# A change to a kernel

A Trainium2 kernel in Tile. Each change is traced through the code before it is run; then its result is given, and at the end why.

## The inputs

From the reference program:

~~~python
D_MODEL = 1024
BATCH = 1
SEQ = 2048
DEPTH = 1
DEC_BATCH = 1
DEC_SEQ = 64
PAST_LEN = 1024
CHUNK = 64
D_MIX = D_MODEL
HEAD_DIM = 64
D_ATTN = D_MIX // 2
D_CMLP = D_MIX - D_ATTN
N_HEADS = D_ATTN // HEAD_DIM
N_KV_HEADS = 2
GQA_GROUP = N_HEADS // N_KV_HEADS
D_KV = N_KV_HEADS * HEAD_DIM
WINDOW = 128
N_PREV_CHUNKS = WINDOW // CHUNK
ROPE_DIM = HEAD_DIM // 4
ROPE_THETA = 500000.0
CMLP_BLOCK = 128
CMLP_GROUP_DIM = 64
CMLP_GROUPS = D_CMLP // CMLP_GROUP_DIM
D_IN = D_ATTN + 2 * D_KV + 2 * D_CMLP
D_FF = ((-(-8 * D_MODEL // 3) + 255) // 256) * 256
ALPHA = (2 * DEPTH) ** 0.25
BETA = (8 * DEPTH) ** -0.25
LN_EPS = 1e-5
NEG_INF = -1e30
kernel_name = "hybrid_swa_sink_chunk_gmlp_stream_step"
_first_inputs = setup_inputs
_narrow_inputs = setup_inputs
~~~

The reference program's inputs, by name, type and shape:

~~~text
x_prompt: float32 [1, 2048, 1024]
x_sample: float32 [1, 64, 1024]
cache_win_k: float32 [1, 1, 128, 2, 64]
cache_win_v: float32 [1, 1, 128, 2, 64]
w_in: float32 [1, 1024, 1792]
ln_v_g: float32 [1, 512]
ln_v_b: float32 [1, 512]
attn_sinks: float32 [1, 8]
w_spatial: float32 [1, 8, 128, 128]
b_spatial: float32 [1, 8, 128]
norm_attn_g: float32 [1, 512]
norm_cmlp_g: float32 [1, 512]
w_out: float32 [1, 1024, 1024]
ln1_g: float32 [1, 1024]
ln1_b: float32 [1, 1024]
w_gate_up: float32 [1, 1024, 5632]
w_down: float32 [1, 2816, 1024]
ln2_g: float32 [1, 1024]
ln2_b: float32 [1, 1024]
~~~

## The kernel

This version passes the check below.

~~~python
from contextlib import ExitStack
import concourse.bass as bass
import concourse.tile as tile
from concourse import mybir
from concourse._compat import with_exitstack
from concourse.masks import make_identity
F32 = mybir.dt.float32
F32R = mybir.dt.float32r
AF = mybir.ActivationFunctionType
ALU = mybir.AluOpType
AX = mybir.AxisListType
PSUM = bass.MemoryType.PSUM
DRAM = bass.MemoryType.DRAM
P = 128
D = 1024
KD = D // P
NP = 16
NT = 17
SEQ = 2048
DEC = 64
TOK = SEQ + DEC
DFF = 2816
NFF = DFF // P
ALPHA = 2.0 ** 0.25
EPS = 1e-5
GRP = {"A": (0, 512), "B": (512, 256), "C": (768, 512), "D": (1280, 512)}
NB = 4
TB = TOK // NB
NH = TB // 2
PARTS = [[(106 * i, min(106, TB - 106 * i)) for i in range(5)]] * 3 + [
    [(88 * i, 88) for i in range(3)] + [(264, 100), (364, 100), (464, DEC)]]
def rows(t):
    return P if t < NP else DEC
@with_exitstack
def hybrid_step(ctx: ExitStack, tc: tile.TileContext, x_prompt, x_sample, xT_prompt, xT_sample, cache_kT, cache_v, w_in,
                ln_v_g, ln_v_b, sinks, w_spatialT, vecs, w_out, w_gate_up, w_down, ln2_g, ln2_b, rope,
                y_prompt, y_sample, wk_p, wv_p, nk_s, nv_s, nvm_s):
    nc = tc.nc
    ctx.enter_context(tc.manual_schedule())
    x_prompt, x_sample = x_prompt[0], x_sample[0]
    cache_v = cache_v[0, 0]
    w_in, w_out, w_down = w_in[0], w_out[0], w_down[0]
    y_prompt, y_sample = y_prompt[0], y_sample[0]
    def x_rows(t):
        return x_prompt[t * P:(t + 1) * P] if t < NP else x_sample
    const = ctx.enter_context(tc.tile_pool(name="const", bufs=1))
    dram = ctx.enter_context(tc.tile_pool(name="dram", bufs=1, space=DRAM))
    wpool = ExitStack()
    wp = wpool.enter_context(tc.tile_pool(name="wp", bufs=14, side="right"))
    cat_d = [dram.tile([P, KD, P], F32, name=f"cat_d{t}") for t in range(NT)]
    y_d = [dram.tile([P, KD, TB], F32, name=f"y_d{b}") for b in range(NB - 1)]
    h_d = [dram.tile([P, KD, TB], F32, name=f"h_d{b}") for b in range(NB)]
    ident = const.tile([P, P], F32, name="ident")
    make_identity(nc, ident)
    neg_half = const.tile([P, 1], F32, name="neg_half")
    nc.gpsimd.memset(neg_half, -0.5)
    ps1 = ctx.enter_context(tc.tile_pool(name="ps1", bufs=2, space=PSUM))
    rstd_a = const.tile([P, NT], F32, name="rstd_a")
    vecT = const.tile([P, 32], F32, name="vecT")
    def rstd(out, var, m, pool):
        e = pool.tile([P, 1], F32, name="rs_e", tag="rs_e", bufs=4)
        nc.vector.tensor_scalar(e[:m], var, EPS, None, op0=ALU.add)
        nc.gpsimd.tensor_tensor(out=out, in0=e[:m], in1=neg_half[:m], op=ALU.pow)
    m1 = ExitStack()
    mp = m1.enter_context(tc.tile_pool(name="mp", bufs=2))
    def r4(name):
        return mp.tile([P, D], F32, name=name, tag="r4", bufs=4)
    x_t, xT, w_hl = {}, {}, {}
    def load_x(t):
        x_t[t] = r4("x").rearrange("p (k q) -> p k q", q=P)[:, :, :rows(t)]
        src = xT_prompt[t] if t < NP else xT_sample
        for h in range(2):
            nc.sync.dma_start(out=x_t[t][:, 4 * h:4 * h + 4], in_=src[:, 4 * h:4 * h + 4])
    def split(hi, lo, src, on=None):
        nc.scalar.copy(hi, src)
        (on or nc.vector).tensor_tensor(out=lo, in0=src, in1=hi.bitcast(F32), op=ALU.subtract)
    w_raw = {}
    def load_w(g):
        c0, n = GRP[g]
        kk = 2048 // n
        for k0 in range(0, KD, kk):
            st = kk // 2
            big = wp.tile([P, kk, n], F32, name=f"w{g}{k0}r", tag="W") if g != "D" else None
            for j in range(0, kk, st):
                raw = r4("wraw").rearrange("p (k c) -> p k c", c=n) if g == "D" else big[:, j:j + st]
                nc.sync.dma_start(
                    out=raw, in_=w_in[(k0 + j) * P:(k0 + j + st) * P, c0:c0 + n].rearrange("(k p) c -> p k c", p=P))
                w_raw[g, k0 + j] = raw
            if g == "D":
                split_w(g, k0)
    def split_w(g, k0):
        n = GRP[g][1]
        kk = 2048 // n
        st = kk // 2
        hi = wp.tile([P, kk, n], F32R, name=f"w{g}{k0}h", tag="W")
        lo = wp.tile([P, kk, n], F32R, name=f"w{g}{k0}l", tag="W")
        for j in range(0, kk, st):
            split(hi[:, j:j + st], lo[:, j:j + st], w_raw.pop((g, k0 + j)))
            for i in range(st):
                w_hl[g, k0 + j + i] = (hi[:, j + i], lo[:, j + i])
    def xT_half(t, h):
        m = rows(t)
        hi = mp.tile([P, 4, P], F32R, name="xh", tag="xh", bufs=4)
        lo = mp.tile([P, 4, P], F32R, name="xl", tag="xl", bufs=4)
        split(hi[:, :, :m], lo[:, :, :m], x_t[t][:, 4 * h:4 * h + 4], nc.gpsimd if t > 1 else None)
        for j in range(4):
            xT[t, 4 * h + j] = (hi[:, j, :m], lo[:, j, :m])
    def mm3(out, parts):
        n = len(parts)
        for i, ((ah, al), (bh, bl)) in enumerate(parts):
            nc.tensor.matmul(out, ah, bh, start=(i == 0), stop=False)
            nc.tensor.matmul(out, ah, bl, start=False, stop=False)
            nc.tensor.matmul(out, al, bh, start=False, stop=(i == n - 1))
    def proj(t, g):
        n = GRP[g][1]
        pj = ps1.tile([P, 512], F32, name="pj", tag="pj")
        mm3(pj[:rows(t), :n], [(xT[t, k], w_hl[g, k]) for k in range(KD)])
        return pj
    qk_t, vd, uu, vm, kb, qT = {}, {}, {}, {}, {}, {}
    def do_A(t):
        m = rows(t)
        pj = proj(t, "A")
        qk = qk_t[t] = mp.tile([P, 640], F32, name="qk", tag="qk", bufs=2)
        nc.scalar.copy(qk[:m, 0:512].rearrange("p (j g d) -> p g j d", j=4, g=2),
                       pj[:m].rearrange("p (g j d) -> p g j d", g=2, j=4))
    def dup_v(t, src):
        m = rows(t)
        vd[t] = mp.tile([P, 2, 2, 64], F32, name="vd", tag="vd", bufs=3)
        nc.vector.tensor_copy(vd[t][:m], src.rearrange("p (g d) -> p g d", g=2).unsqueeze(2).to_broadcast([m, 2, 2, 64]))
    def key_buf(t):
        if t not in kb:
            kb[t] = mp.tile([P, 2 * P], F32, name="kb", tag="kb", bufs=3)
        return kb[t]
    def do_B(t):
        m = rows(t)
        pj = proj(t, "B")
        qk = qk_t[t]
        nc.scalar.copy(qk[:m, 512:640], pj[:m, 0:128])
        dup_v(t, pj[:m, 128:256])
        xr = qk[:m].rearrange("p (h d) -> p h d", d=64)
        t1 = mp.tile([P, 10, 16], F32, name="rt1", tag="rt1", bufs=1)
        t2 = mp.tile([P, 10, 16], F32, name="rt2", tag="rt2", bufs=1)
        cs = rope_sb[:m, t]
        nc.vector.tensor_tensor(out=t1[:m], in0=xr[:, :, 0:16], in1=cs[:, 0:16].unsqueeze(1).to_broadcast([m, 10, 16]), op=ALU.mult)
        nc.vector.tensor_tensor(out=t2[:m, :, 0:8], in0=xr[:, :, 8:16], in1=cs[:, 16:24].unsqueeze(1).to_broadcast([m, 10, 8]), op=ALU.mult)
        nc.vector.tensor_tensor(out=t2[:m, :, 8:16], in0=xr[:, :, 0:8], in1=cs[:, 24:32].unsqueeze(1).to_broadcast([m, 10, 8]), op=ALU.mult)
        nc.vector.tensor_tensor(out=xr[:, :, 0:16], in0=t1[:m], in1=t2[:m], op=ALU.add)
        if t >= NP - 1:
            ko, vo = (wk_p, wv_p) if t < NP else (nk_s, nv_s)
            nc.gpsimd.dma_start(out=ko[0, 0], in_=qk[:m, 512:640].rearrange("p (g d) -> p g d", g=2))
            nc.gpsimd.dma_start(out=vo[0, 0], in_=vd[t][:m, :, 0, :])
    def qk_T(t):
        m = rows(t)
        qk = qk_t[t]
        pq = ps1.tile([P, 4, P], F32, name="qTp", tag="x", bufs=6)
        for j in range(4):
            nc.tensor.transpose(pq[:, j, :m], qk[:m, j * P:(j + 1) * P], ident[:m, :m])
        q = qT[t] = mp.tile([P, 2, 4, 64], F32, name="qT", tag="qT", bufs=2)
        ne = m // 64
        nc.scalar.copy(q[:, :ne].rearrange("p e j q -> p j e q"), pq[:, :, :m].rearrange("p j (e q) -> p j e q", e=ne))
        pk = ps1.tile([P, P], F32, name="kTp", tag="x", bufs=6)
        nc.tensor.transpose(pk[:, :m], qk[:m, 512:640], ident[:m, :m])
        nc.vector.tensor_copy(key_buf(t)[:, P:P + m], pk[:, :m])
        if t < NP - 1:
            nc.vector.tensor_copy(key_buf(t + 1)[:, 0:P], pk[:, :m])
    def do_C(t):
        m = rows(t)
        pj = proj(t, "C")
        pr = t // 2
        if pr not in uu:
            uu[pr] = mp.tile([P, 2, 512], F32, name="uu", tag="uu", bufs=2)
            vm[pr] = mp.tile([P, 2, 512], F32, name="vm", tag="vm", bufs=1)
        nc.scalar.activation(uu[pr][:m, t % 2], pj[:m], AF.Gelu_apprx_tanh)
    def do_D(t):
        m = rows(t)
        pj = proj(t, "D")
        v = mp.tile([P, 512], F32, name="vr", tag="vr", bufs=3)
        nc.scalar.activation(v[:m], pj[:m], AF.Gelu_apprx_tanh)
        st = mp.tile([P, 6], F32, name="vst", tag="vst", bufs=2)
        nc.vector.bn_stats(st[:m], v[:m])
        mv = mp.tile([P, 2], F32, name="vmv", tag="vmv", bufs=2)
        nc.vector.bn_aggr(mv[:m], st[:m])
        rs = mp.tile([P, 1], F32, name="vrs", tag="vrs", bufs=2)
        rstd(rs[:m], mv[:m, 1:2], m, mp)
        nc.vector.tensor_scalar(v[:m], v[:m], mv[:m, 0:1], rs[:m], op0=ALU.subtract, op1=ALU.mult)
        nc.vector.tensor_tensor(out=v[:m], in0=v[:m], in1=lnv_g[:m], op=ALU.mult)
        nc.vector.tensor_tensor(out=vm[t // 2][:m, t % 2], in0=v[:m], in1=lnv_b[:m], op=ALU.add)
        if t == NP:
            nc.gpsimd.dma_start(out=nvm_s[0, 0].rearrange("t g d -> t (g d)"), in_=vm[t // 2][:m, 0])
    def gate(pr):
        ts_ = [t for t in (2 * pr, 2 * pr + 1) if t < NT]
        m, n = rows(ts_[0]), len(ts_)
        u, v = uu.pop(pr), vm.pop(pr)
        co = u
        for h in range(2):
            pg = ps1.tile([P, 4, 2, 64], F32, name="pg", tag="x", bufs=6)
            for j in range(4):
                g = 4 * h + j
                nc.tensor.matmul(pg[:m, j, :n], wsT[:m, g, :m], v[:m, :n, g * 64:(g + 1) * 64], start=True, stop=True)
            for j in range(4):
                g = 4 * h + j
                nc.vector.scalar_tensor_tensor(
                    out=co[:m, :n, g * 64:(g + 1) * 64], in0=pg[:m, j, :n], scalar=vecT[:m, g:g + 1],
                    in1=u[:m, :n, g * 64:(g + 1) * 64], op0=ALU.add, op1=ALU.mult)
        co_t[pr] = co
        for i, t in enumerate(ts_):
            sq = mp.tile([P, 512], F32, name="sq", tag="vr", bufs=3)
            ss = mp.tile([P, 1], F32, name="css", tag="css", bufs=2)
            nc.scalar.activation(sq[:m], co[:m, i], AF.Square, accum_out=ss[:m])
            nc.vector.tensor_scalar(ss[:m], ss[:m], 1.0 / 512, None, op0=ALU.mult)
            rs = mp.tile([P, 1], F32, name="crs", tag="crs", bufs=2)
            rstd(rs[:m], ss[:m], m, mp)
            nc.vector.tensor_scalar(co[:m, i], co[:m, i], rs[:m], None, op0=ALU.mult)
    def gate_T(t):
        m, i = rows(t), t % 2
        co = co_t[t // 2]
        pc = ps1.tile([P, 4, P], F32, name="pc", tag="x", bufs=6)
        for j in range(4):
            nc.tensor.transpose(pc[:, j, :m], co[:m, i, j * P:(j + 1) * P], ident[:m, :m])
        cc = mp.tile([P, 4, P], F32, name="cc", tag="cat", bufs=3)
        nc.vector.tensor_copy(cc[:, :, :m], pc[:, :, :m])
        nc.gpsimd.dma_start(out=cat_d[t][:, 4:8, :m], in_=cc[:, :, :m])
    co_t = {}
    pe_t, pT_t, ca_t, sqr_t = {}, {}, {}, {}
    def spans(t):
        lo = 0 if t > 0 else P
        return (lo, 192), ((192 if t > 0 else 256, 384) if t < NP else None)
    def attn_S(t, g):
        kq = key_buf(t)
        (e0, e1), odd = spans(t)
        both = ((e0, e1), odd) if odd else ((e0, e1),)
        sl = slice(0, 4) if odd else slice(0, 4, 2)
        ss = {}
        gs = slice(64 * g, 64 * g + 64)
        mx = mp.tile([P, 4], F32, name="mx", tag="mx", bufs=2)
        for p in range(2):
            s_ = ss[p] = ps1.tile([P, 384], F32, name="S", tag="x", bufs=6)
            q = qT[t][gs, :, 2 * p:2 * p + 2, :]
            nc.tensor.matmul(s_[:, e0:e1], q[:, 0].rearrange("p j q -> p (j q)"), kq[gs, e0:e1], start=True, stop=True)
            if odd:
                nc.tensor.matmul(s_[:, odd[0]:384], q[:, 1].rearrange("p j q -> p (j q)"),
                                 kq[gs, odd[0] - 128:256], start=True, stop=True)
            if t > 0 and odd:
                nc.vector.tensor_reduce(out=mx[:, 2 * p:2 * p + 2], in_=s_.rearrange("p (e c) -> p e c", e=2), op=ALU.max, axis=AX.X)
            else:
                for e, sp in enumerate(both):
                    nc.vector.tensor_reduce(out=mx[:, 2 * p + e:2 * p + e + 1], in_=s_[:, sp[0]:sp[1]], op=ALU.max, axis=AX.X)
        nm = mp.tile([P, 4], F32, name="nm", tag="nm", bufs=2)
        dd = mp.tile([P, 4], F32, name="dd", tag="dd", bufs=2)
        nc.vector.scalar_tensor_tensor(out=nm[:, sl], in0=mx[:, sl], scalar=-0.125, in1=nsink[:, g, sl], op0=ALU.mult, op1=ALU.min)
        nc.vector.tensor_tensor(out=dd[:, sl], in0=nm[:, sl], in1=nsink[:, g, sl], op=ALU.subtract)
        es = mp.tile([P, 4], F32, name="es", tag="es", bufs=2)
        den = mp.tile([P, 4], F32, name="den", tag="den", bufs=2)
        pe = mp.tile([P, 2, 384], F32, name="pe", tag="pp", bufs=3)
        nc.scalar.activation(es[:, sl], dd[:, sl], AF.Exp)
        for p in range(2):
            for e, sp in enumerate(both):
                i = 2 * p + e
                nc.scalar.activation(pe[:, p, sp[0]:sp[1]], ss[p][:, sp[0]:sp[1]], AF.Exp, scale=0.125,
                                     bias=nm[:, i:i + 1], accum_out=den[:, i:i + 1])
        nc.vector.tensor_tensor(out=den[:, sl], in0=den[:, sl], in1=es[:, sl], op=ALU.add)
        nc.vector.reciprocal(out=den[:, sl], in_=den[:, sl])
        for p in range(2):
            for e, sp in enumerate(both):
                i = 2 * p + e
                nc.vector.tensor_scalar(pe[:, p, sp[0]:sp[1]], pe[:, p, sp[0]:sp[1]], den[:, i:i + 1], None, op0=ALU.mult)
        pe_t[t, g] = pe
    def attn_T(t, g):
        pe = pe_t.pop((t, g))
        (e0, e1), odd = spans(t)
        mid = (P, 256) if (t > 0 and odd) else (P, 192)
        w = mid[1] - mid[0]
        pt = mp.tile([P, 3, 2, P], F32, name="pT", tag="pp", bufs=3)
        for p in range(2):
            tp = ps1.tile([P, 3, P], F32, name="pTp", tag="x", bufs=6)
            if t > 0:
                nc.tensor.transpose(tp[:, 0], pe[:, p, 0:P], ident)
            nc.tensor.transpose(tp[:w, 1], pe[:, p, mid[0]:mid[1]], ident)
            if odd:
                nc.tensor.transpose(tp[:, 2], pe[:, p, 256:384], ident)
            if t > 0 and odd:
                (nc.vector.tensor_copy if p else nc.scalar.copy)(pt[:, :, p], tp)
            else:
                if t > 0:
                    nc.vector.tensor_copy(pt[:, 0, p], tp[:, 0])
                nc.vector.tensor_copy(pt[:w, 1, p], tp[:w, 1])
                if odd:
                    nc.vector.tensor_copy(pt[:, 2, p], tp[:, 2])
        pT_t[t, g] = pt
    def attn_PV(t, g):
        pt = pT_t.pop((t, g))
        odd = spans(t)[1]
        vt = vd[t][:, g].rearrange("p r d -> p (r d)")
        prev = vd[t - 1 if t < NP else "c"][:, g].rearrange("p r d -> p (r d)") if t > 0 else None
        ne = 2 if odd else 1
        o = [ps1.tile([P, 2, 2, 64], F32, name=f"o{e}", tag="x", bufs=6) for e in range(ne)]
        oe = o[0].rearrange("p a b q -> p (a b q)")
        if t > 0:
            nc.tensor.matmul(oe, prev, pt[:, 0], start=True, stop=False)
        nc.tensor.matmul(oe, vt[0:64], pt[0:64, 1], start=(t == 0), stop=True)
        if odd:
            oo = o[1].rearrange("p a b q -> p (a b q)")
            nc.tensor.matmul(oo, vt, pt[:, 2], start=True, stop=(t == 0))
            if t > 0:
                nc.tensor.matmul(oo, prev[64:P], pt[64:P, 1], start=False, stop=True)
        if g == 0:
            ca_t[t] = mp.tile([P, 4, P], F32, name="ca", tag="cat", bufs=3)
        ca = ca_t[t]
        sq = mp.tile([P, 512], F32, name="osq", tag="vr", bufs=3)
        nq = 256 * ne
        for e in range(ne):
            for hh in range(2):
                hs = slice(64 * hh, 64 * hh + 64)
                nc.vector.tensor_copy(ca[hs, 2 * g:2 * g + 2, 64 * e:64 * e + 64], o[e][hs, :, hh, :])
            nc.scalar.activation(sq[:, 256 * e:256 * e + 256], o[e].rearrange("p a b q -> p (a b q)"), AF.Square)
        sr = mp.tile([P, 2, 64], F32, name="sr", tag="sr", bufs=3)
        nc.vector.tensor_reduce(out=sr[:, :ne], in_=sq[:, :nq].rearrange("p (e h q) -> p e q h", e=ne, h=4), op=ALU.add, axis=AX.X)
        sqr_t[t, g] = sr
    def attn_end(t):
        m = rows(t)
        ca = ca_t.pop(t)
        nc.gpsimd.dma_start(out=cat_d[t][:, 0:4, :m], in_=ca[:, :, :m])
        pr = ps1.tile([P, 2], F32, name="prm", tag="x", bufs=6)
        for g in range(2):
            sr = sqr_t.pop((t, g)).rearrange("p e q -> p (e q)")
            nc.tensor.matmul(pr[:m], sr[:, :m], rms_w, start=(g == 0), stop=(g == 1))
        ms = mp.tile([P, 1], F32, name="ams", tag="ams", bufs=2)
        nc.vector.tensor_copy(ms[:m], pr[:m, 0:1])
        rstd(rstd_a[:m, t:t + 1], ms[:m], m, mp)
    load_x(0)
    load_w("A")
    load_x(1)
    load_w("B")
    rope_sb = mp.tile([P, NT, 32], F32, name="rope_sb", tag="rope", bufs=1)
    nc.scalar.dma_start(out=rope_sb, in_=rope)
    nc.scalar.dma_start(out=vecT, in_=vecs)
    sk = mp.tile([P, 8], F32, name="sk", tag="sk", bufs=1)
    nc.scalar.dma_start(out=sk, in_=sinks[0:1, :].to_broadcast([P, 8]))
    lnv_g = mp.tile([P, 512], F32, name="lnv_g", tag="lnv_g", bufs=1)
    nc.scalar.dma_start(out=lnv_g, in_=ln_v_g[0:1, :].to_broadcast([P, 512]))
    lnv_b = mp.tile([P, 512], F32, name="lnv_b", tag="lnv_b", bufs=1)
    nc.scalar.dma_start(out=lnv_b, in_=ln_v_b[0:1, :].to_broadcast([P, 512]))
    rms_w = mp.tile([P, 2], F32, name="rms_w", tag="rms_w", bufs=1)
    nc.gpsimd.memset(rms_w, 0.5 / 512)
    xT_half(0, 0)
    split_w("A", 0)
    xT_half(0, 1)
    split_w("A", 4)
    do_A(0)
    xT_half(1, 0)
    xT_half(1, 1)
    load_w("C")
    split_w("B", 0)
    do_A(1)
    nsink = mp.tile([P, 2, 4], F32, name="nsink", tag="nsink", bufs=1)
    for r in range(2):
        rs_ = slice(64 * r, 64 * r + 64)
        for e in range(2):
            nc.vector.tensor_scalar(nsink[rs_, :, e::2], sk[rs_].rearrange("a (g p r) -> a g p r", g=2, p=2)[:, :, :, r],
                                    -1.0, None, op0=ALU.mult)
    do_B(0)
    split_w("C", 0)
    do_B(1)
    split_w("C", 4)
    wsT = mp.tile([P, 8, P], F32, name="wsT", tag="wsT", bufs=1)
    nc.sync.dma_start(out=wsT, in_=w_spatialT)
    load_w("D")
    load_x(2)
    load_x(3)
    do_C(0)
    qk_T(0)
    do_C(1)
    qk_T(1)
    attn_S(0, 0)
    attn_S(0, 1)
    nc.vector.memset(wsT[64:P, :, 0:64], 0.0)
    do_D(0)
    attn_T(0, 0)
    attn_T(0, 1)
    do_D(1)
    xT_half(2, 0)
    attn_PV(0, 0)
    xT_half(2, 1)
    attn_PV(0, 1)
    ck_t = [None]
    def cache_tile():
        ck = r4("ck")[:, 0:128]
        nc.sync.dma_start(out=key_buf(NP)[:, 0:P], in_=cache_kT)
        nc.sync.dma_start(out=ck, in_=cache_v.rearrange("t g d -> t (g d)"))
        ck_t[0] = ck
    def cache_v_tile():
        ck = ck_t.pop()
        vd["c"] = mp.tile([P, 2, 2, 64], F32, name="vdc", tag="vd", bufs=3)
        nc.vector.tensor_copy(vd["c"], ck.rearrange("p (g d) -> p g d", g=2).unsqueeze(2).to_broadcast([P, 2, 2, 64]))
    wo, wo_raw = {}, {}
    def load_wo(hf, n):
        for j in range(0, 4, 2):
            raw = r4("woraw").rearrange("p (k c) -> p k c", c=512)
            nc.sync.dma_start(out=raw, in_=w_out[(4 * hf + j) * P:(4 * hf + j + 2) * P, n * 512:(n + 1) * 512]
                              .rearrange("(k p) c -> p k c", p=P))
            wo_raw[hf, n, j] = raw
    def split_wo(hf, n):
        hi = wp.tile([P, 4, 512], F32R, name=f"wo{hf}{n}h", tag="W")
        lo = wp.tile([P, 4, 512], F32R, name=f"wo{hf}{n}l", tag="W")
        for j in range(0, 4, 2):
            raw = wo_raw.pop((hf, n, j))
            for i in range(2):
                gcol = vecT[:, 8 + 4 * hf + j + i:9 + 4 * hf + j + i]
                nc.scalar.activation(hi[:, j + i], raw[:, i], AF.Copy, scale=gcol)
                nc.vector.scalar_tensor_tensor(out=lo[:, j + i], in0=raw[:, i], scalar=gcol,
                                               in1=hi[:, j + i].bitcast(F32), op0=ALU.mult, op1=ALU.subtract)
                wo[n, 4 * hf + j + i] = (hi[:, j + i], lo[:, j + i])
    for t in range(2, NT):
        a = t - 1
        if t + 2 < NT:
            load_x(t + 2)
        if t == NP:
            cache_tile()
        attn_S(a, 0)
        do_A(t)
        attn_S(a, 1)
        if t == NP:
            load_wo(0, 0)
            load_wo(0, 1)
        attn_end(a - 1)
        if t + 1 < NT:
            xT_half(t + 1, 0)
        do_B(t)
        attn_T(a, 0)
        if t % 2 == 0:
            gate(t // 2 - 1)
        do_C(t)
        if t == NP:
            split_wo(0, 0)
            load_wo(1, 0)
        attn_PV(a, 0)
        attn_T(a, 1)
        qk_T(t)
        do_D(t)
        if t + 1 < NT:
            xT_half(t + 1, 1)
        if t % 2 == 0:
            gate_T(t - 2)
            gate_T(t - 1)
        if t == NP:
            split_wo(0, 1)
            load_wo(1, 1)
        attn_PV(a, 1)
    cat_t, xr_t = {}, {}
    def m2_load(t):
        m = rows(t)
        s = wp.tile([P, 2, D], F32, name="catx", tag="W")
        nc.sync.dma_start(out=s[:, 0].rearrange("p (k q) -> p k q", q=P)[:, :, :m], in_=cat_d[t][:, :, :m])
        nc.sync.dma_start(out=s[:m, 1], in_=x_rows(t))
        cat_t[t] = s
    def m2_split(t):
        m = rows(t)
        s = cat_t[t][:, 0].rearrange("p (k q) -> p k q", q=P)
        c = wp.tile([P, 2, KD, P], F32R, name="cathl", tag="W")
        split(c[:, 0, :, :m], c[:, 1, :, :m], s[:, :, :m])
        xr_t[t] = c
    def m2_mm(t):
        m = rows(t)
        c = xr_t.pop(t)
        tt = cat_t[t][:, 1]
        for n in range(2):
            po = [ps1.tile([P, 512], F32, name=f"po{h}", tag="x", bufs=6) for h in range(2)]
            ts_ = tt[:m, n * 512:(n + 1) * 512]
            for h in range(2):
                mm3(po[h][:m], [((c[:, 0, k, :m], c[:, 1, k, :m]), wo[n, k]) for k in range(4 * h, 4 * h + 4)])
            nc.scalar.activation(ts_, ts_, AF.Copy, scale=ALPHA)
            nc.vector.scalar_tensor_tensor(out=ts_, in0=po[0][:m], scalar=rstd_a[:m, t:t + 1], in1=ts_, op0=ALU.mult, op1=ALU.add)
            nc.vector.tensor_tensor(out=ts_, in0=po[1][:m], in1=ts_, op=ALU.add)
    def m2_ln(t):
        m = rows(t)
        tt = cat_t[t][:, 1]
        st = const.tile([P, 2, 6], F32, name="hst", tag="hst", bufs=2)
        for n in range(2):
            nc.vector.bn_stats(st[:m, n], tt[:m, n * 512:(n + 1) * 512])
        mv = const.tile([P, 2], F32, name="hmv", tag="hmv", bufs=2)
        nc.vector.bn_aggr(mv[:m], st[:m])
        rs = const.tile([P, 1], F32, name="hrs", tag="hrs", bufs=2)
        rstd(rs[:m], mv[:m, 1:2], m, const)
        nc.vector.tensor_scalar(tt[:m], tt[:m], mv[:m, 0:1], rs[:m], op0=ALU.subtract, op1=ALU.mult)
    def m2_T(t):
        m = rows(t)
        tt = cat_t[t][:, 1]
        hT = cat_t[t][:, 0].rearrange("p (k q) -> p k q", q=P)
        for h in range(2):
            pt = ps1.tile([P, 4, P], F32, name="hTp", tag="pj")
            for j in range(4):
                k = 4 * h + j
                nc.tensor.transpose(pt[:, j, :m], tt[:m, k * P:(k + 1) * P], ident[:m, :m])
            for j in range(4):
                k = 4 * h + j
                if j % 2:
                    nc.vector.tensor_scalar(hT[:, k, :m], pt[:, j, :m], vecT[:, 16 + k:17 + k], vecT[:, 24 + k:25 + k],
                                            op0=ALU.mult, op1=ALU.add)
                else:
                    nc.scalar.activation(hT[:, k, :m], pt[:, j, :m], AF.Identity, scale=vecT[:, 16 + k:17 + k],
                                         bias=vecT[:, 24 + k:25 + k])
        a = t * P
        while a < t * P + m:
            b, o = divmod(a, TB)
            n = min(TB - o, t * P + m - a)
            nc.scalar.dma_start(out=h_d[b][:, :, o:o + n], in_=hT[:, :, a - t * P:a - t * P + n])
            a += n
        del cat_t[t]
    forms = {}
    def prep_steps(b):
        t = {}
        def load(key, kk, kh, sh):
            t[key, kk] = f1.tile([P, 2, NH], F32, name="hraw", tag="hraw", bufs=4)
            k0 = 4 * kh + 2 * kk
            nc.sync.dma_start(out=t[key, kk], in_=h_d[b][:, k0:k0 + 2, sh * NH:(sh + 1) * NH])
        def sub(out, x, y, kk):
            if (out, kk) not in t:
                t[out, kk] = f1.tile([P, 2, NH], F32, name="hsum", tag="hsum", bufs=2)
            nc.gpsimd.tensor_tensor(out=t[out, kk], in0=t[x, kk], in1=t[y, kk], op=ALU.subtract)
        def put(prod, key, kk):
            if kk == 0:
                forms[b, prod] = f1.tile([P, 2, 4, NH], F32R, name=f"hf{prod}", tag=f"hf{prod}", bufs=1)
            o = forms[b, prod][:, :, 2 * kk:2 * kk + 2]
            split(o[:, 0], o[:, 1], t[key, kk])
        for at_, fn, *args in (
                (-14, load, "b11", 0, 0), (-14, load, "b12", 0, 1), (-8, put, 1, "b11"), (-8, sub, "t", "b12", "b11"),
                (-5, put, 5, "t"), (-7, load, "b22", 1, 1), (-4, sub, "t", "b22", "t"), (-3, put, 6, "t"),
                (-3, sub, "b12", "b22", "b12"), (-2, put, 7, "b12"), (-2, load, "b21", 1, 0), (0, put, 2, "b21"),
                (0, sub, "t", "b21", "t"), (2, put, 4, "t"), (3, put, 3, "b22")):
            for kk in range(2):
                a = args if fn is load else args + [kk]
                if fn is load:
                    a = [args[0], kk] + args[1:]
                yield at_ + kk, lambda fn=fn, a=a: fn(*a)
    a = NT - 1
    cache_v_tile()
    attn_S(a, 0)
    attn_S(a, 1)
    split_wo(1, 0)
    m2_load(0)
    attn_end(a - 1)
    m2_split(0)
    gate(NT // 2)
    split_wo(1, 1)
    attn_T(a, 0)
    attn_T(a, 1)
    m2_load(1)
    m2_split(1)
    attn_PV(a, 0)
    attn_PV(a, 1)
    gate_T(a)
    attn_end(a)
    m1.close()
    fl = ExitStack()
    f1 = fl.enter_context(tc.tile_pool(name="f1", bufs=1))
    for t in range(NT):
        m2_mm(t)
        m2_ln(t)
        if t + 2 < NT:
            m2_load(t + 2)
        if t:
            m2_T(t - 1)
        if t + 2 < NT:
            m2_split(t + 2)
        if t == 7:
            prep = [f for _, f in sorted(prep_steps(0), key=lambda e: e[0])]
        if t >= 7:
            for _ in range(3):
                if prep:
                    prep.pop(0)()
    m2_T(NT - 1)
    wpool.close()
    f2 = fl.enter_context(tc.tile_pool(name="f2", bufs=1, side="right"))
    ln2g = f2.tile([P, D], F32, name="ln2g")
    nc.scalar.dma_start(out=ln2g, in_=ln2_g[0:1, :].to_broadcast([P, D]))
    ln2b = f2.tile([P, D], F32, name="ln2b")
    nc.scalar.dma_start(out=ln2b, in_=ln2_b[0:1, :].to_broadcast([P, D]))
    gu_raw, gu_src, wf = {}, {}, {}
    def load_gu(b, i):
        for w in range(2):
            raw = f1.tile([P, KD, P], F32, name="guraw", tag="raw", bufs=4)
            nc.sync.dma_start(out=raw, in_=w_gate_up[w, i])
            gu_raw[b, i, w] = raw
    def sums(b, i):
        g, u = gu_raw.pop((b, i, 0)), gu_raw.pop((b, i, 1))
        src = {1: g[:, 0:4], 2: g[:, 4:8], 4: u[:, 4:8]}
        for key, x, y, op in ((5, u[:, 0:4], u[:, 4:8], ALU.add), (6, 5, src[1], ALU.subtract),
                              (7, src[1], u[:, 0:4], ALU.subtract)):
            x, y = (src[a] if isinstance(a, int) else a for a in (x, y))
            src[key] = f2.tile([P, 4, P], F32, name="wsum", tag="wsum", bufs=4)
            nc.gpsimd.tensor_tensor(out=src[key], in0=x, in1=y, op=op)
        gu_src[b, i] = src
    def form(b, i, prod):
        f = f2.tile([P, 2, 4, P], F32R, name="wf", tag="wf", bufs=8)
        src = gu_src[b, i][prod]
        split(f[:, 0], f[:, 1], src, nc.gpsimd if prod in (1, 2) else None)
        wf[b, i, prod] = f
        if prod == 6:
            s4 = gu_src[b, i][3] = src
            nc.gpsimd.tensor_tensor(out=s4, in0=gu_src[b, i][2], in1=src, op=ALU.subtract)
    wd, d_raw = {}, {}
    def load_d(b, i, h):
        raw = f2.tile([P, 512], F32, name="draw", tag="draw", bufs=4)
        nc.sync.dma_start(out=raw, in_=w_down[i * P:(i + 1) * P, h * 512:(h + 1) * 512])
        d_raw[b, i, h] = raw
    def split_d(b, i, h):
        hl = f2.tile([P, 2, 512], F32R, name="wd", tag="wd", bufs=5)
        split(hl[:, 0], hl[:, 1], d_raw.pop((b, i, h)))
        wd[b, i, h] = hl
    ff, acc, part = {}, {}, {}
    def tmp(name):
        return f2.tile([P, NH], F32, name=name, tag="tmp", bufs=8)
    def product(b, i, prod):
        n = NH
        w, h = wf.pop((b, i, prod)), forms[b, prod]
        bank = {1: "A", 6: "A", 7: "A", 4: "A", 2: "B", 5: "C", 3: "C"}[prod]
        new = prod in (1, 2, 5)
        if new:
            acc[i, bank] = ps1.tile([P, 512], F32, name=f"acc{bank}", tag="x", bufs=6)
        ps = acc[i, bank][:, :n]
        for k in range(4):
            wh, wl, hh, hl = w[:, 0, k], w[:, 1, k], h[:, 0, k, :n], h[:, 1, k, :n]
            nc.tensor.matmul(ps, wh, hh, start=(new and k == 0), stop=False, skip_group_check=not new)
            nc.tensor.matmul(ps, wh, hl, start=False, stop=False, skip_group_check=not new)
            nc.tensor.matmul(ps, wl, hh, start=False, stop=(k == 3), skip_group_check=not new)
        def keep(key):
            part[i, key] = tmp(key)
            nc.scalar.copy(part[i, key][:, :n], ps)
        def add(key, to):
            part[i, key] = tmp(key)
            nc.vector.tensor_tensor(out=part[i, key][:, :n], in0=ps, in1=part.pop((i, to))[:, :n] if to != "a2" else part[i, to][:, :n], op=ALU.add)
        def out(sh, g, u):
            nc.vector.tensor_tensor(out=g, in0=u, in1=g, op=ALU.mult)
            f = ff[b, i][:, :, sh * n:(sh + 1) * n]
            split(f[:, 0], f[:, 1], g)
        if prod == 1:
            keep("a0")
        elif prod == 6:
            keep("a1")
        elif prod == 7:
            keep("a2")
            c = acc[i, "C"][:, :n]
            part[i, "c22"] = tmp("c22")
            nc.vector.tensor_tensor(out=part[i, "c22"][:, :n], in0=c, in1=part.pop((i, "a2"))[:, :n], op=ALU.add)
        elif prod == 2:
            add("c11", "a0")
            g = part[i, "c11"][:, :n]
            nc.scalar.activation(g, g, AF.Silu)
        elif prod == 4:
            ff[b, i] = f2.tile([P, 2, TB], F32R, name="ff", tag="ff", bufs=4)
            out(0, part.pop((i, "c11"))[:, :n], ps)
        elif prod == 3:
            add("c12", "a1")
            g = part.pop((i, "c12"))[:, :n]
            nc.scalar.activation(g, g, AF.Silu)
            out(1, g, part.pop((i, "c22"))[:, :n])
    def down(b, c, j, s):
        sl = slice(s * NH, (s + 1) * NH)
        js = slice(j % 4 * P, (j % 4 + 1) * P)
        on_x = (2 * j + s) % 3 == 2
        pd = ps1.tile([P, 512], F32, name="pd", tag="x" if on_x else "pj", bufs=6 if on_x else 2)
        mm3(pd[:, :NH], [((wd[b, i, j // 4][:, 0, js], wd[b, i, j // 4][:, 1, js]), (ff[b, i][:, 0, sl], ff[b, i][:, 1, sl]))
                         for i in (2 * c, 2 * c + 1)])
        y = yT[j][:, sl]
        if c == 0:
            nc.vector.scalar_tensor_tensor(out=y, in0=y, scalar=ALPHA, in1=pd[:, :NH], op0=ALU.mult, op1=ALU.add)
        else:
            nc.vector.tensor_tensor(out=y, in0=pd[:, :NH], in1=y, op=ALU.add)
        if c == NFF // 2 - 1 and s == 1 and b < NB - 1:
            nc.sync.dma_start(out=y_d[b][:, j], in_=yT[j])
            new_y(b + 1, j)
    yT = {}
    def new_y(b, j):
        yT[j] = f2.tile([P, TB], F32, name="yT", tag="yT", bufs=KD)
        nc.sync.dma_start(out=yT[j], in_=h_d[b][:, j])
    def finish_steps(b, o, m):
        z, s_ = [], {}
        def fetch():
            if b < NB - 1:
                for h in range(2):
                    s_["y", h] = f1.tile([P, 4, 132], F32, name="yf", tag="hraw", bufs=4)
                    nc.sync.dma_start(out=s_["y", h][:, :, :m], in_=y_d[b][:, 4 * h:4 * h + 4, o:o + m])
        def rows_of():
            s_["st"] = f2.tile([P, 2, 6], F32, name="yst", tag="yst", bufs=3)
            for h in range(2):
                pt = ps1.tile([P, 512], F32, name="yTp", tag="pj")
                for j in range(4):
                    y = s_["y", h][:, j, :m] if b < NB - 1 else yT[4 * h + j][:, o:o + m]
                    nc.tensor.transpose(pt[:m, j * P:(j + 1) * P], y, ident)
                nc.vector.bn_stats(s_["st"][:m, h], pt[:m])
                z.append(f2.tile([P, 512], F32, name="z", tag="draw", bufs=4) if h == 0 else
                         f1.tile([P, 2 * NH], F32, name="z", **({"tag": "hsum", "bufs": 2} if b < NB - 1 else
                                                                 {"tag": "hraw", "bufs": 4}))[:, :512])
                nc.scalar.copy(z[h][:m], pt[:m])
        def moments():
            s_["mv"] = f2.tile([P, 2], F32, name="ymv", tag="ymv", bufs=3)
            nc.vector.bn_aggr(s_["mv"][:m], s_["st"][:m])
            s_["rs"] = f2.tile([P, 2], F32, name="yrs", tag="yrs", bufs=3)
            rstd(s_["rs"][:m, 0:1], s_["mv"][:m, 1:2], m, f2)
        def norm():
            mv, rs = s_["mv"], s_["rs"]
            nc.vector.scalar_tensor_tensor(out=rs[:m, 1:2], in0=mv[:m, 0:1], scalar=-1.0, in1=rs[:m, 0:1],
                                           op0=ALU.mult, op1=ALU.mult)
            for h in range(2):
                nc.scalar.activation(z[h][:m], z[h][:m], AF.Identity, scale=rs[:m, 0:1], bias=rs[:m, 1:2])
        def gain():
            for h in range(2):
                nc.vector.tensor_tensor(out=z[h][:m], in0=z[h][:m], in1=ln2g[:m, h * 512:(h + 1) * 512], op=ALU.mult)
        def shift():
            t0 = b * TB + o
            dst = y_prompt[t0:t0 + m] if t0 < SEQ else y_sample
            for h in range(2):
                hs = slice(h * 512, (h + 1) * 512)
                nc.gpsimd.tensor_tensor(out=z[h][:m], in0=z[h][:m], in1=ln2b[:m, hs], op=ALU.add)
                nc.sync.dma_start(out=dst[:, hs], in_=z[h][:m])
        return [fetch, rows_of, moments, norm, gain, shift]
    order = []
    for b in range(NB):
        for i in range(NFF):
            order.append((b, i, 1))
            if i:
                order += [(b, i - 1, 4), (b, i - 1, 3)]
            order += [(b, i, p) for p in (5, 6, 2, 7)]
        order += [(b, NFF - 1, 4), (b, NFF - 1, 3)]
    LOOK = 5
    made = 0
    def make(upto):
        nonlocal made
        while made < min(upto, len(order)):
            b, i, p = order[made]
            if p == 1:
                sums(b, i)
            form(b, i, p)
            made += 1
            if p == 3:
                nx = b * NFF + i + 2
                if nx < NB * NFF:
                    load_gu(nx // NFF, nx % NFF)
    load_gu(0, 0)
    load_gu(0, 1)
    make(LOOK)
    todo = {}
    def at(pos, f):
        todo.setdefault(pos, []).append(f)
    start = {}
    for pos, o in enumerate(order):
        start[o] = pos
    NO = len(order) // NB
    for j in range(KD):
        at(8, lambda j=j: new_y(0, j))
    for b in range(NB):
        first, last = b * NO, b == NB - 1
        if b:
            for k, e in enumerate(PARTS[b - 1]):
                for q, f in enumerate(finish_steps(b - 1, *e)):
                    at(first + 32 + 14 * k + (0, 2, 3, 4, 5, 6)[q], f)
        for c in range(NFF // 2):
            p0 = start[b, 2 * c + 1, 3]
            for h in range(2):
                for i in (2 * c, 2 * c + 1):
                    at(p0 - 5 + 5 * h, lambda b=b, i=i, h=h: load_d(b, i, h))
                    at(p0 - 1 + 6 * h, lambda b=b, i=i, h=h: split_d(b, i, h))
            for k in range(16):
                at(p0 + (2, 3, 4, 4, 5, 6, 7, 7, 8, 9, 10, 10, 11, 12, 13, 13)[k],
                   lambda b=b, c=c, k=k: down(b, c, k // 2, k % 2))
        if not last:
            for pos, f in prep_steps(b + 1):
                at(first + NO - 1 + pos, f)
    for pos, (b, i, p) in enumerate(order):
        make(pos + 1 + LOOK)
        product(b, i, p)
        for f in todo.pop(pos, []):
            f()
    assert all(k > pos for k in todo)
    for k in sorted(todo):
        for f in todo[k]:
            f()
    tail = [finish_steps(NB - 1, *e)[1:] for e in PARTS[NB - 1]]
    for k in range(len(tail) + 4):
        for q in range(5):
            if 0 <= k - q < len(tail):
                tail[k - q][q]()
    fl.close()
_OUTS = [((1, 2048, 1024), 'float32'), ((1, 64, 1024), 'float32'), ((1, 1, 128, 2, 64), 'float32'),
         ((1, 1, 128, 2, 64), 'float32'), ((1, 1, 64, 2, 64), 'float32'), ((1, 1, 64, 2, 64), 'float32'),
         ((1, 1, 64, 8, 64), 'float32')]
def _rope_table():
    import numpy as np
    f = np.float32
    inv = np.power(f(500000.0), -np.arange(8, dtype=f) * f(2.0 / 16), dtype=f)
    pos = np.zeros((17, 128), f)
    pos[:16] = np.arange(2048, dtype=f).reshape(16, 128)
    pos[16, :64] = 1024 + np.arange(64, dtype=f)
    ang = pos[:, :, None] * inv
    c, s = np.cos(ang), np.sin(ang)
    return np.ascontiguousarray(np.concatenate([c, c, -s, s], -1).transpose(1, 0, 2).astype(f))
def _layout(inputs):
    import numpy as np
    a = {k: np.asarray(v) for k, v in inputs.items()}
    def features(x):
        return x.reshape(-1, KD, P).transpose(2, 1, 0)
    xp = a["x_prompt"][0].reshape(NP, P, KD, P).transpose(0, 3, 2, 1)
    cols = np.concatenate([a[n].reshape(-1, P) for n in ("b_spatial", "norm_attn_g", "norm_cmlp_g", "ln1_g", "ln1_b")]).T
    gu = a["w_gate_up"].reshape(KD, P, 2, NFF, P).transpose(2, 3, 1, 0, 4)
    named = [("x_prompt", a["x_prompt"]), ("x_sample", a["x_sample"]), ("xT_prompt", xp),
             ("xT_sample", features(a["x_sample"])), ("cache_kT", a["cache_win_k"].reshape(P, P).T),
             ("cache_v", a["cache_win_v"]), ("w_in", a["w_in"]), ("ln_v_g", a["ln_v_g"]), ("ln_v_b", a["ln_v_b"]),
             ("sinks", a["attn_sinks"]), ("w_spatialT", a["w_spatial"][0].transpose(2, 0, 1)), ("vecs", cols),
             ("w_out", a["w_out"]), ("w_gate_up", gu), ("w_down", a["w_down"]), ("ln2_g", a["ln2_g"]),
             ("ln2_b", a["ln2_b"]), ("rope", _rope_table())]
    return [(n, np.ascontiguousarray(v)) for n, v in named]
def kernel(**inputs):
    import numpy as _np
    import concourse.bacc as _bacc
    import concourse.tile as _tile
    from concourse import mybir as _mybir
    from concourse.bass_utils import run_bass_kernel_spmd as _run
    nc = _bacc.Bacc("TRN2", target_bir_lowering=False, num_devices=1)
    arrays, args = {}, []
    for name, a in _layout(inputs):
        arrays[f"in_{name}_dram"] = a
        args.append(nc.dram_tensor(f"in_{name}_dram", a.shape, _mybir.dt.from_np(a.dtype), kind="ExternalInput").ap())
    for i, (shape, dtype) in enumerate(_OUTS):
        dt = _mybir.dt.from_np(_np.dtype(dtype))
        args.append(nc.dram_tensor(f"out_{i}_dram", shape, dt, kind="ExternalOutput").ap())
    with _tile.TileContext(nc) as tc:
        hybrid_step(tc, *args)
    r = _run(nc, [arrays], core_ids=[0])
    return tuple(r.results[0][f"out_{i}_dram"] for i in range(len(_OUTS)))
~~~

## The check

Each version is built for the chip and then run in the instruction-level simulator with its race detector on. The run must end, and the outputs must be finite and agree with the reference within bounds. A version can fail by a data race, a semaphore race, a deadlock, NaN or inf, wrong values, a read of memory that it has not written, or a refusal by the build. The simulator fills memory that was never written with NaN and refuses most reads of bytes that still belong to an earlier tile. Tile gives a tile its slot at its first write; tiles of one tag take their slots in the order in which the code first writes them, while other ready work may be reordered; a deadlock over slots is found when the kernel is built. The race detector takes semaphore waits and drains, with what follows from them, as order. Queue order serves between TensorE's matmuls and transposes, except in the row-tile case below; on another engine it does not order a compute instruction's write after an earlier compute instruction's read, whatever the distance. It also counts as data races, when nothing orders them, two engines on one PSUM bank and 32-partition quadrant, reads included; two matmuls from different row tiles of one tiling mode into one bank and quadrant; and two Pool instructions in which different Q7 cores both read or both write the same 16 partitions, the cores being counted from each operand's start partition. A wait on an engine's compute instruction covers its earlier compute instructions. Most reads of SBUF or PSUM bytes last written under another tensor's name are refused, padding included.

## Change 1, to the kernel above

~~~diff
--- before.py
+++ after.py
@@ -666,10 +666,9 @@
             nc.vector.scalar_tensor_tensor(out=y, in0=y, scalar=ALPHA, in1=pd[:, :NH], op0=ALU.mult, op1=ALU.add)
         else:
             nc.vector.tensor_tensor(out=y, in0=pd[:, :NH], in1=y, op=ALU.add)
-        if c == NFF // 2 - 1 and s == 1 and b < NB - 1:
-            nc.sync.dma_start(out=y_d[b][:, j], in_=yT[j])
-            new_y(b + 1, j)
     yT = {}
+    def spill_y(b, j):
+        nc.sync.dma_start(out=y_d[b][:, j], in_=yT[j])
     def new_y(b, j):
         yT[j] = f2.tile([P, TB], F32, name="yT", tag="yT", bufs=KD)
         nc.sync.dma_start(out=yT[j], in_=h_d[b][:, j])
@@ -680,18 +679,19 @@
                 for h in range(2):
                     s_["y", h] = f1.tile([P, 4, 132], F32, name="yf", tag="hraw", bufs=4)
                     nc.sync.dma_start(out=s_["y", h][:, :, :m], in_=y_d[b][:, 4 * h:4 * h + 4, o:o + m])
-        def rows_of():
-            s_["st"] = f2.tile([P, 2, 6], F32, name="yst", tag="yst", bufs=3)
-            for h in range(2):
-                pt = ps1.tile([P, 512], F32, name="yTp", tag="pj")
-                for j in range(4):
-                    y = s_["y", h][:, j, :m] if b < NB - 1 else yT[4 * h + j][:, o:o + m]
-                    nc.tensor.transpose(pt[:m, j * P:(j + 1) * P], y, ident)
-                nc.vector.bn_stats(s_["st"][:m, h], pt[:m])
-                z.append(f2.tile([P, 512], F32, name="z", tag="draw", bufs=4) if h == 0 else
-                         f1.tile([P, 2 * NH], F32, name="z", **({"tag": "hsum", "bufs": 2} if b < NB - 1 else
-                                                                 {"tag": "hraw", "bufs": 4}))[:, :512])
-                nc.scalar.copy(z[h][:m], pt[:m])
+        def rows_of(h):
+            pt = ps1.tile([P, 512], F32, name="yTp", **({"tag": "pj"} if b < NB - 1 else {"tag": "x", "bufs": 6}))
+            for j in range(4):
+                y = s_["y", h][:, j, :m] if b < NB - 1 else yT[4 * h + j][:, o:o + m]
+                nc.tensor.transpose(pt[:m, j * P:(j + 1) * P], y, ident)
+            z.append(f2.tile([P, 512], F32, name="z", tag="draw", bufs=4) if h == 0 else
+                     f1.tile([P, 2 * NH], F32, name="z", **({"tag": "hsum", "bufs": 2} if b < NB - 1 else
+                                                            {"tag": "hraw", "bufs": 4}))[:, :512])
+            nc.scalar.copy(z[h][:m], pt[:m])
+        def stats(h):
+            if h == 0:
+                s_["st"] = f2.tile([P, 2, 6], F32, name="yst", tag="yst", bufs=3)
+            nc.vector.bn_stats(s_["st"][:m, h], z[h][:m])
         def moments():
             s_["mv"] = f2.tile([P, 2], F32, name="ymv", tag="ymv", bufs=3)
             nc.vector.bn_aggr(s_["mv"][:m], s_["st"][:m])
@@ -713,7 +713,7 @@
                 hs = slice(h * 512, (h + 1) * 512)
                 nc.gpsimd.tensor_tensor(out=z[h][:m], in0=z[h][:m], in1=ln2b[:m, hs], op=ALU.add)
                 nc.sync.dma_start(out=dst[:, hs], in_=z[h][:m])
-        return [fetch, rows_of, moments, norm, gain, shift]
+        return [fetch, lambda: rows_of(0), lambda: (rows_of(1), stats(0)), lambda: stats(1), moments, norm, gain, shift]
     order = []
     for b in range(NB):
         for i in range(NFF):
@@ -753,7 +753,7 @@
         if b:
             for k, e in enumerate(PARTS[b - 1]):
                 for q, f in enumerate(finish_steps(b - 1, *e)):
-                    at(first + 32 + 14 * k + (0, 2, 3, 4, 5, 6)[q], f)
+                    at(first + 32 + 14 * k + (0, 2, 3, 4, 5, 6, 7, 8)[q], f)
         for c in range(NFF // 2):
             p0 = start[b, 2 * c + 1, 3]
             for h in range(2):
@@ -761,11 +761,21 @@
                     at(p0 - 5 + 5 * h, lambda b=b, i=i, h=h: load_d(b, i, h))
                     at(p0 - 1 + 6 * h, lambda b=b, i=i, h=h: split_d(b, i, h))
             for k in range(16):
-                at(p0 + (2, 3, 4, 4, 5, 6, 7, 7, 8, 9, 10, 10, 11, 12, 13, 13)[k],
-                   lambda b=b, c=c, k=k: down(b, c, k // 2, k % 2))
+                pos = p0 + (2, 3, 4, 4, 5, 6, 7, 7, 8, 9, 10, 10, 11, 12, 13, 13)[k]
+                if last and c == NFF // 2 - 1:
+                    at(p0 + 2 + k, lambda b=b, c=c, k=k: down(b, c, k % 8, k // 8))
+                    continue
+                at(pos, lambda b=b, c=c, k=k: down(b, c, k // 2, k % 2))
+                if c == NFF // 2 - 1 and not last and k % 2:
+                    at(pos + 2, lambda b=b, j=k // 2: spill_y(b, j))
+                    at(pos + 4, lambda b=b, j=k // 2: new_y(b + 1, j))
         if not last:
             for pos, f in prep_steps(b + 1):
                 at(first + NO - 1 + pos, f)
+    for k, e in enumerate(PARTS[NB - 1]):
+        _, r0, r1, s1, *more = finish_steps(NB - 1, *e)
+        for q, f in enumerate([lambda r0=r0, r1=r1: (r0(), r1()), s1] + more):
+            at(len(order) + (10, 12, 14, 17, 18, 19)[k] + (0, 0, 0, 1, 2, 3)[q], f)
     for pos, (b, i, p) in enumerate(order):
         make(pos + 1 + LOOK)
         product(b, i, p)
@@ -775,11 +785,6 @@
     for k in sorted(todo):
         for f in todo[k]:
             f()
-    tail = [finish_steps(NB - 1, *e)[1:] for e in PARTS[NB - 1]]
-    for k in range(len(tail) + 4):
-        for q in range(5):
-            if 0 <= k - q < len(tail):
-                tail[k - q][q]()
     fl.close()
 _OUTS = [((1, 2048, 1024), 'float32'), ((1, 64, 1024), 'float32'), ((1, 1, 128, 2, 64), 'float32'),
          ((1, 1, 128, 2, 64), 'float32'), ((1, 1, 64, 2, 64), 'float32'), ((1, 1, 64, 2, 64), 'float32'),
~~~

### Trace

1. The diff, hunk by hunk.
   - `down`: loses the spill DMA to `y_d[b][:, j]` and the call `new_y(b + 1, j)`.
   - `spill_y(b, j)`: new, the same DMA from `yT[j]`.
   - `rows_of(h)`: does one half per call. Its `yTp` bank is tag "pj" for b<3 and "x" (bufs 6) for b=3. `z` is still in "draw" and "hsum"/"hraw".
   - `stats(h)`: new, allocates `yst` at h=0; `bn_stats` now reads `z[h]` (SBUF) instead of `pt` (PSUM).
   - The returned list has 8 entries, with offsets (0,2,3,4,5,6,7,8).
   - Last c of the last block: `down(b, c, k % 8, k // 8)` at `p0 + 2 + k`.
   - Other blocks: `spill_y` at pos+2 and `new_y` at pos+4 for odd k.
   - The last block's finish steps go into `todo` at `len(order) + (10,12,14,17,18,19)[k] + (0,0,0,1,2,3)[q]`; the old tail loop is removed.

2. Position arithmetic. A block has 5 + 21·7 + 2 = 154 entries, so `len(order)` is 616. For i<21, `start[b,i,3]` is 7+7i in the block, and for i=21 it is 153. Hence p0 = 14+14c for c=0..9 and 153 for c=10. In block 3, c=10 has p0 = 615.

3. Is each `yT[j]` spilled after its last `down` and replaced before the next block uses it? Odd k has offsets 3,4,6,7,9,10,12,13, so with c=10 the downs fall at next-block positions 2,3,5,6,8,9,11,12, the spills at 4,5,7,8,10,11,13,14 and `new_y` at 6,7,9,10,12,13,15,16. `spill_y` reads the dictionary entry before `new_y` replaces it. The next block's first down (c=0, p0=14, k=0) is at 16 and touches j=0, replaced at 6. j=7 is replaced at 16 and first used at 27. The spill covers both halves, since s=0 precedes s=1 for the same j. The order is closed by these numbers.

4. Slots of "yT" (bufs 8): `new_y(b+1,0)` at position 6 takes the slot of the old j=0, whose last reader is the spill at 4. Each later j follows the same pattern, so no first write needs a release that comes later in the code.

5. Does `fetch` read `y_d` before it is full? The first fetch is at next-block position 32; the last spill is issued at 14. Tile tracks the DRAM tile, so the fetch waits for the spill's completion.

6. Finish steps for b<3. Unit k starts at 32+14k: fetch 32, r0 34, r1 with `stats(0)` 35, `stats(1)` 36, moments 37, norm 38, gain 39, shift 40 for k=0. `z.append` runs in r0, then r1, so `z[0]` and `z[1]` exist when `stats` reads them, and `norm` overwrites them only at 38. `bn_stats` reads `z[h][:m]`, 512 fp32 per partition, all written by the copy of `pt[:m]`. VectorE may read SBUF, so the operand is legal, and the values equal those of `pt`.

7. Can the longer life of `z[0]` block "draw" (bufs 4)? It lives 34 to 40 for k=0. Neighbouring loads with p0=28 are at 23 and 28, split at 27 and 33. With p0=42 they are at 37 and 42, split at 41 and 47. At 37 there are three live tiles, and at 42 `z` has been released. For k=4 it lives 90 to 96, against loads at 93 and 98; the same fit. "hsum" (bufs 2) holds `z[1]` from 35 to 40, the next at 49; prep's own use of "hsum" begins near 145. "hraw" holds `yf` from 32 to 35. No cycle arises.

8. Last block's reordered downs. s=0 for j=0..7 runs at 617..624, s=1 at 625..632. Are the weights ready? `split_d` for h=0 is at 614 and for h=1 at 620. The first j=4 down is k=4, at 621, one position after. "wd" (bufs 5): the four c=10 tiles stay live to the end, and they need slots of c=9, whose last down is at 602+13 = 615. Enough slots are free. `ff[3,21]` gets its second half at 615, before 617.

9. Tail transposes. Rows run at 626, 628, 630, 633, 634, 635. Parts 0..2 cover columns 0..264, exactly half s=0, finished at 624. Parts 3..5 (264..364, 364..464, 464..528) come at 633 or later, after the last s=1 down at 632. So every `yT` column read holds its final value. Part 5 gives t0 = 1584+464 = 2048, which selects `y_sample`, m=64.

10. Unpacking: `_, r0, r1, s1, *more` leaves moments, norm, gain, shift; with the pair and `s1` that is six entries for six offsets. `stats(0)` sits in r1's tuple, so `yst` is allocated before `s1`. Both halves are written before `moments`, which is at the same position but later in the insertion order. Lambdas bind r0, r1, b, j and k as defaults. The assertion `all(k > pos for k in todo)` sees pos 615 and keys from 617 up.

11. Tail slots. Part k's `z` lives from its rows to shift three positions later: 626–629, 628–631, 630–633, 633–636, 634–637, 635–638. With bufs 4, part 4 (634) takes a slot freed at 629, part 5 (635) one freed at 631. The loads' last split is at 620, well before 626. "yst", "ymv" and "yrs" have 3 slots: part 3 reuses part 0's after 627, part 4 reuses part 1's after 629, part 5 reuses part 2's after 631.

12. Are those reuses on VectorE ordered under the detector, which does not accept queue order for a write after a read? Part 2's norm on VectorE waits for GpSimd's `pow`, which waited on a VectorE instruction after `bn_aggr`. That covers `yst`. Its gain at 632 waits for ScalarE's norm, which waited on the VectorE read of `mv`. That covers `ymv` before 635. The earlier parts have more distance and the same waits.

13. PSUM. "x" stays at 6 banks and "pj" at 2. In the tail `yTp` shares "x" with some `pd` tiles; each is drained by a copy or add placed immediately after it, so a slot never waits on later code. Each tile fills a bank, and dropping `bn_stats` on `pt` leaves ScalarE as its only reader. Only rows `[:m]` are read, all transposed into first.

14. Weighing. No step left a fault standing. The riskiest new access is the tail's transposes of `yT` columns 0..264 while s=1 is still being accumulated; `down(b, c, k % 8, k // 8)` at `p0 + 2 + k` puts every s=0 write at 624 or earlier, ahead of 626. No new space is taken. The forecast is that the version passes.

Verdict before the run: it passes the check (chance of passing: 92 in 100).

### Result

The version passed the check.

## Why change 1 passed

A near version deadlocked:

~~~text
DeadlockException: Deadlock detected!
Tile z_26553 (needed by I-26554, InstTensorCopy from kernel.py::690) is waiting for a slot of tag 'draw' of pool 'f2' (bufs=4); all of that tag's slots are held by z_26490, z_26497, z_26513, z_26530.
Tile yTp_26574 (needed by I-26575, InstMatmult from kernel.py::686) is waiting for a slot of tag 'pj' of pool 'ps1' (bufs=2); all of that tag's slots are held by yTp_26548, yTp_26555.
If the tiles on a line above must be live at the same time, raise bufs= for their tag or give some of them another tag.
  line 829, in kernel: with _tile.TileContext(nc) as tc:
~~~

From that version to this one:

~~~diff
--- before.py
+++ after.py
@@ -681,5 +681,5 @@
                     nc.sync.dma_start(out=s_["y", h][:, :, :m], in_=y_d[b][:, 4 * h:4 * h + 4, o:o + m])
         def rows_of(h):
-            pt = ps1.tile([P, 512], F32, name="yTp", tag="pj")
+            pt = ps1.tile([P, 512], F32, name="yTp", **({"tag": "pj"} if b < NB - 1 else {"tag": "x", "bufs": 6}))
             for j in range(4):
                 y = s_["y", h][:, j, :m] if b < NB - 1 else yT[4 * h + j][:, o:o + m]
@@ -763,4 +763,7 @@
             for k in range(16):
                 pos = p0 + (2, 3, 4, 4, 5, 6, 7, 7, 8, 9, 10, 10, 11, 12, 13, 13)[k]
+                if last and c == NFF // 2 - 1:
+                    at(p0 + 2 + k, lambda b=b, c=c, k=k: down(b, c, k % 8, k // 8))
+                    continue
                 at(pos, lambda b=b, c=c, k=k: down(b, c, k // 2, k % 2))
                 if c == NFF // 2 - 1 and not last and k % 2:
@@ -770,4 +773,8 @@
             for pos, f in prep_steps(b + 1):
                 at(first + NO - 1 + pos, f)
+    for k, e in enumerate(PARTS[NB - 1]):
+        _, r0, r1, s1, *more = finish_steps(NB - 1, *e)
+        for q, f in enumerate([lambda r0=r0, r1=r1: (r0(), r1()), s1] + more):
+            at(len(order) + (10, 12, 14, 17, 18, 19)[k] + (0, 0, 0, 1, 2, 3)[q], f)
     for pos, (b, i, p) in enumerate(order):
         make(pos + 1 + LOOK)
@@ -779,9 +786,4 @@
         for f in todo[k]:
             f()
-    tail = [finish_steps(NB - 1, *e)[1:] for e in PARTS[NB - 1]]
-    for k in range(len(tail) + 6):
-        for q in range(7):
-            if 0 <= k - q < len(tail):
-                tail[k - q][q]()
     fl.close()
 _OUTS = [((1, 2048, 1024), 'float32'), ((1, 64, 1024), 'float32'), ((1, 1, 128, 2, 64), 'float32'),
~~~

The easiest place to break was the life of `z[0]`: it takes one of four "draw" slots at its `nc.scalar.copy` and gives it back only after `shift`. The new list cuts the finish into more stages. In the near version's tail loop each was one step apart, so part k took a slot at step k and freed it at step k+6. Part 4's copy at step 4 therefore stood ahead of part 0's `norm`, which is `tail[k - q][q]` with q=4 in that same step, on ScalarE. That copy waited for part 0's `shift`, which waited through `gain` for that `norm`: a cycle.

The message shows it: `z_26553` waits on 'draw', held by four tiles, likely parts 0 to 3. The 'pj' line is likely a consequence, one of its two banks waiting for the blocked copy itself and the other for a copy queued behind it.

The line that keeps this version right is `(10, 12, 14, 17, 18, 19)[k] + (0, 0, 0, 1, 2, 3)[q]`. Part 0's shift is at 629 and part 4's rows at 634; part 1's shift is at 631 and part 5's rows at 635. Every needed release precedes its reuse in the code. The rule, that a slot must not wait on work queued behind its own first write, follows from the message and the code.

The earlier five-stage tail passed because part 0's `norm` came at step 2, before part 4's rows.

The trace in hindsight. Step 11 decided it: the intervals 626–629 to 635–638, recounted, never hold more than three "draw" slots by code order, and reused slots are released first. Step 13 closes the PSUM side, and step 10 the unpacking.

Step 14 named the `yT` columns as the riskiest access; the near version's run shows the slot chain of step 11 was the place that broke. The pass settles the slot doubts of steps 4, 7 and 11, since a deadlock over slots is found when the kernel is built; it settles the `yT` ordering and reuse doubts of steps 9 and 12 for the simulator only; no chip run is shown.

To carry over. When a finish sequence is cut into more pipelined stages, count from each slot's first write to its last reader, and check that no release needs an instruction queued on the same engine behind the write that waits for that slot.
